# A change to a kernel

A Trainium2 kernel in raw Bass. Each change is traced through the code before it is run; then its result is given, and at the end why.

## The inputs

From the reference program:

~~~python
D_MODEL = 2048
BATCH = 1
SEQ = 256
DEPTH = 1
GDN_HEADS = 8
GDN_HEAD_DIM = 128
GDN_WIDTH = GDN_HEADS * GDN_HEAD_DIM
GDN_CONV = 4
GDN_CHUNK = 64
MOBA_HEADS = 8
MOBA_HEAD_DIM = 128
MOBA_WIDTH = MOBA_HEADS * MOBA_HEAD_DIM
MOBA_BLOCK = 256
MOBA_TOPK = 3
MOBA_QBLOCK = 64
ROPE_THETA = 500000.0
ROPE_DIM = MOBA_HEAD_DIM // 4
D_FF = 5632
FFN_CONV = 3
NORM_EPS = 1e-6
NEG_INF = -1e30
IN_SPLITS = (3 * GDN_WIDTH, GDN_HEADS, GDN_HEADS, GDN_WIDTH, 3 * MOBA_WIDTH, D_MODEL, D_MODEL)
IN_DIM = sum(IN_SPLITS)
DEPTH_2 = 2
D_MIX = D_MODEL
HEAD_DIM = 128
N_HEADS_A = 8
N_HEADS_B = 8
D_A = N_HEADS_A * HEAD_DIM
D_B = N_HEADS_B * HEAD_DIM
IDX_HEADS = 16
IDX_DIM = 64
TOPK_MAX = 256
Q_BLOCK = 128
RET_CHUNK = 128
N_BUCKETS = 32
MAX_EXACT = 16
MAX_DISTANCE = 128
ROPE_BASE = 10000.0
EPS = 1e-6
IN_SIZES = (D_A, HEAD_DIM, HEAD_DIM, D_A, IDX_HEADS * IDX_DIM, IDX_DIM, IDX_HEADS, D_B, D_B, D_B, D_B)
_drawn_inputs = setup_inputs
def setup_inputs(seed=0):
    out = dict(first_inputs(seed))
    for name, value in second_inputs(seed + 1).items():
        if name != "x":
            out[name + "_2"] = value
    return out
def setup_inputs(seed=0):
    import zlib
    import numpy as np
    out = dict(_drawn_inputs(seed))
    spreads = {}
    factors = {'ln1': 4.019,
     'gdn_norm': 7.1,
     'ln2': 3.595,
     'ffn_conv_bias': 6.709,
     'b_mod_2': 2.699,
     'q_norm_gain_2': 8.0,
     'k_norm_gain_2': 8.0,
     'ret_norm_gain_2': 5.429,
     'rel_bias_2': 4.74}
    for name, (base, spread) in spreads.items():
        noise = np.random.default_rng([zlib.crc32(name.encode()), seed]).standard_normal(out[name].shape)
        drawn = base * np.exp(spread * noise) if base else spread * noise
        out[name] = jnp.asarray(drawn.astype(out[name].dtype))
    for name, factor in factors.items():
        out[name] = (out[name] * factor).astype(out[name].dtype)
    return out
~~~

## The kernel

This version passes the check below. Parts that the changes do not touch are left out, as marked.

~~~python
import math
from contextlib import ExitStack
import concourse.bass as bass
from concourse import mybir
import numpy as np
F32 = mybir.dt.float32
BF16 = mybir.dt.bfloat16
F32R = mybir.dt.float32r
I32 = mybir.dt.int32
ALU = mybir.AluOpType
ACT = mybir.ActivationFunctionType
AX = mybir.AxisListType.X
ADD, SUB, MUL, MAX, MIN = ALU.add, ALU.subtract, ALU.mult, ALU.max, ALU.min
D = 2048
S = 256
KT = D // 128
# ... lines 17 to 23 left out
NSTG = 7
NLENT = 24
CH = 1024
SPL = 128.0
# ... lines 28 to 33 left out
C_INV1, C_INV2, C_SG1, C_SG2, C_THR, NCONST = 928, 929, 930, 931, 932, 936
# ... lines 35 to 72 left out
    for hh in range(8):
# ... lines 74 to 83 left out
        self.sem, self.by, self.n, self.at, self.rehearsal = sem, by, 0, {}, True
    def begin(self):
        self.n, self.rehearsal = 0, False
    def step(self, *event):
        self.n += self.by
        self.at[event] = self.n
        return self.sem, self.by
    def after(self, *event):
        return self.sem, self.at.get(event, 1) if self.rehearsal else self.at[event]
class Slot:
    def __init__(self, at, landed=None, last=10 ** 6):
        self.at, self.landed, self.last, self.users = at, landed, last, []
# ... lines 96 to 98 left out
class Job:
    def __init__(self, kind, *at):
        self.kind, self.at, self.buf, self.hold = kind, at, {}, {}
        self.ps = self.block = self.half = None
    def now(self):
        j = Job(self.kind, *self.at)
        j.buf, j.hold, j.ps, j.block, j.half = dict(self.buf), dict(self.hold), self.ps, self.block, self.half
        return j
def mid(a, n):
    return a.unsqueeze(1).to_broadcast([a.shape[0], n, a.shape[1]])
def rep(a, n):
    return a.unsqueeze(2).to_broadcast([a.shape[0], a.shape[1], n])
# ... lines 111 to 115 left out
        program(nc, t, out, ctx)
PAUSES = {
    "xpose": (2, 1, 1), "setup": (2, 1, 1, 1, 1), "rope": (0, 2, 1), "moba": (1, 1, 1, 4, 2, 1, 1),
    "bd": (0, 3, 1), "convq": (0, 1, 1, 3, 2, 1), "convk": (0, 1, 1, 3, 2, 1), "convv": (0, 1, 1),
    "z": (0, 1), "gdn": (2, 1, 1, 1, 2) + 14 * (1,) + (1, 1, 1, 1, 1, 4, 1, 1), "merge": (0, 0, 1, 1),
# ... lines 121 to 126 stand in the diff
    "vt": ["+b -b@vt_act.copy"],
# ... lines 128 to 134 stand in the diff
    "bd": ["", "", "+b -b@bd_dve.gcn"],
    "convq": ["", "", "+z", "", "+b", "-b@conv_act.root", "-z@conv_dve.inv"],
    "convv": ["", "", "+z", "-z@conv_dve.silu"],
    "z": ["+s", "-s@z_dve.silu"],
    "gdn": ["", "+a +b -a@gdn_dve.gl -b@gdn_act.br", "", "+a +b -a@gdn_dve.at3 -b@gdn_dve.qk3",
# ... lines 140 to 164 left out
def program(nc, t, out, ctx):
# ... lines 166 to 168 left out
    def signal(name, by=1):
        SG_[name] = Signal(ctx.enter_context(nc.semaphore(name)), by)
        return SG_[name]
# ... lines 172 to 179 left out
    X, XR = twice("X", [128, 2, D])
    hh, hhi = twice("hh", [128, KT, S])
    hlo = sb("hlo", [128, KT, S], F32R)
    cst = sb("cst", [128, NCONST])
# ... lines 184 to 186 left out
    stg = sb("stg", [128, NSTG, 512])
# ... lines 188 to 202 left out
    ident = cst[:, C_ID:C_ID + 128]
# ... lines 204 to 210 left out
    flat2 = lambda v: v.rearrange("p a s -> p (a s)")
    pair = lambda v: v.rearrange("p (h s) -> p h s", h=2)
    ssq, ssf = sm[:, 0:8], sm[:, 352:360]
    rst, rs2 = sm[:, 8:12], sm[:, 360:364]
    eps_c, eps4_c, eps512_c, eps128_c = (sm[:, i:i + 1] for i in (12, 13, 14, 15))
    bd, gd, bet, gcn = two(sm[:, 16:48]), two(sm[:, 48:64]), two(sm[:, 64:80]), two(sm[:, 80:96])
# ... lines 217 to 224 left out
    gsp, shp = sm[:, 464:480], sm[:, 480:496]
    GQ, GK, GV = carve(0, 8, S), carve(2048, 8, S), carve(4096, 8, S)
    MQ, MK, MV = carve(6144, 8, S), carve(8192, 8, S), carve(10240, 2, GW)
# ... lines 228 to 276 left out
    def col(name, i):
        return VT[:, vec[name] + i:vec[name] + i + 1]
    def cols(name, i, n):
        return VT[:, vec[name] + i:vec[name] + i + n]
    in_x = [signal(f"in_x{i}", 16) for i in range(2)]
    in_const, in_vec0, in_vec, in_rows = (signal(f"in_{n}", 16) for n in ("const", "vec0", "vec", "rows"))
    own = [Slot((ring[:, i, :], ringr[:, i, :]), signal(f"in_ring{i}", 16)) for i in range(R1)]
    own_w1 = [Slot(w1[:, i, :]) for i in range(R2)]
    in_gate = [signal(f"in_gate{i}", 16) for i in range(2)]
    in_x2 = [signal(f"in_again{i}", 16) for i in range(2)]
    in_final, in_bias, in_decay, stored = (signal(n, 16) for n in ("in_final_norm", "in_bias", "in_decay", "stored"))
    in_lent = [signal(f"in_lent{i}", 16) for i in range(NLENT)]
    w1_done, w2_done, gemm = signal("w1_done"), signal("w2_done"), signal("gemm_done")
    mod_dve, modend_pe, modend_dve = signal("mod_dve"), signal("modend_pe"), signal("modend_dve")
# ... lines 291 to 297 stand in the diff
    moba_pe, moba_act, moba_dve = (signal(f"moba_{n}") for n in ("pe", "act", "dve"))
    bd_pe, bd_act, bd_dve = (signal(f"bd_{n}") for n in ("pe", "act", "dve"))
    conv_pe, conv_act, conv_dve = (signal(f"conv_{n}") for n in ("pe", "act", "dve"))
    z_act, z_dve = signal("z_act"), signal("z_dve")
    gdn_pe, gdn_act, gdn_dve, gdn_pool = (signal(f"gdn_{n}") for n in ("pe", "act", "dve", "pool"))
    gb_act, yb_dve = signal("gb_act"), signal("yb_dve")
    merge_act, merge_dve, merge_pool = (signal(f"merge_{n}") for n in ("act", "dve", "pool"))
    resid_dve, half_dve, down_dve = signal("resid_dve"), signal("half_dve"), signal("down_dve")
    up_act, up_dve, up_pool = (signal(f"up_{n}") for n in ("act", "dve", "pool"))
# ... lines 307 to 318 left out
    chunks, blocks, steps = [], [], []
    def add(w, c0, n, kt, orient, x, kind, at, need=None, dup=False, fresh=False, k0=0):
# ... lines 321 to 329 left out
    short, queue = [], []
# ... lines 331 to 334 left out
    slot, held, wslot, wheld, loans = {}, {}, {}, {}, {}
    norm_now, mod_uses, modends = [0], [], []
    def event(text, job):
        s, ev = text.split(".")
        return SG_[s], (ev, *job.at)
# ... lines 340 to 345 stand in the diff
            if seg == 0:
                return [("+", "s"), ("+", "b"), ("-", "s", [(norm_pe, ("bc", n))])]
            u = [("+", f"s{2 * seg - 2}")] if seg <= 8 else [("-", "b", [(norm_dve, ("s", n, 14))])]
            return u + ([("-", f"s{2 * seg - 4}", [(lo, ("lo", n, 2 * seg - 4))])] if seg > 1 else [])
        kinds = USES.get(job.kind, ())
        u = []
        for part in (kinds[seg] if seg < len(kinds) else "").split():
            name, _, given = part[1:].partition("@")
            u.append((part[0], name, [event(g, job) for g in given.split("&")] if given else None))
        return u
    def phase(job, seg):
        for sign, name, *given in uses_of(job, seg):
            pool = free_stages if name[0] in "sz" else free_banks
            if sign == "+":
                take(job, name, pool)
            else:
                pool.append((job.buf[name], given[0]))
        steps.append(("phase", job.now(), seg))
    def inline(kind, *at):
        job = Job(kind, *at)
        for seg in range(len(PAUSES.get(kind, ())) + 1):
            phase(job, seg)
    def enqueue(q, jobs, seg=0):
        q.append([[(j, s, (PAUSES[j.kind] + (0,))[s]) for j in jobs
                   for s in range(seg, len(PAUSES[j.kind]) + (j is jobs[-1]))], 0])
    def step_jobs():
        for q, n in ((short, len(short)), (queue, 2)):
            for line in q[:n]:
# ... lines 374 to 376 left out
                if line[0]:
                    job, seg, pause = line[0].pop(0)
# ... lines 379 to 386 left out
        kind, b, k, m = chunks[j]
# ... lines 388 to 401 left out
    def next_split():
        j = at_split[0]
        while j < len(chunks) and chunks[j][0] == "mod":
            j += 1
        while w1_free and w1_free[0][0].last < j:
            w1_free.pop(0)
        return j if w1_free and j < at_send[0] else None
    def ensure(j):
        while at_split[0] <= min(j, len(chunks) - 1):
# ... lines 411 to 418 stand in the diff
            s, after = raw_free.pop(0)
            j = at_send[0]
            if s.last < j:
                continue
# ... lines 423 to 427 left out
        kind, b, k, m = chunks[j]
# ... lines 429 to 449 left out
    def norm(meanwhile=()):
        for line in xlines:
            while line[0]:
                phase(*line[0].pop(0)[:2])
        xlines.clear()
        job = Job("norm", norm_now[0])
        for seg in range(10):
            phase(job, seg)
            if 2 * seg - 2 in meanwhile:
                ensure(meanwhile[2 * seg - 2])
        norm_now[0] += 1
    def evacuate(b):
        kind, at = b["kind"], b["at"]
# ... lines 463 to 477 left out
        for hf, job in enumerate(jobs):
# ... lines 479 to 493 left out
        if kind in ("resid", "down") or (kind == "oevac" and at[0] == 0):
# ... lines 495 to 506 left out
    def run_block(n, b, j):
# ... lines 508 to 510 left out
        b["clear"] = emptied[n % 2]
        while True:
            kind, cb, k0, m = chunks[j]
            if kind == "mod":
                ring_free(j)
# ... lines 516 to 522 stand in the diff
            ring_free(j)
            j += 1
            if k0 + m == b["kt"]:
                break
            step_jobs()
        emptied[n % 2] = evacuate(b)
        step_jobs()
# ... lines 530 to 551 stand in the diff
        add(W1, 4112 + 512 * blk, 512, KT, "CM", "h0", "rope", ("mq", blk), None if blk else [first_norm], fresh=not blk)
        add(W1, 5136 + 512 * blk, 512, KT, "CM", "h0", "rope", ("mk", blk))
        add(W1, 6160 + 512 * blk, 512, KT, "TM", "h0", "mv", (blk,))
    add(W1, 3072, 16, KT, "TM", "h0", "bd", (), [launch(*[Job("moba", hp) for hp in range(4)])])
    def qkv(blk):
        for kind, c0 in (("q", 0), ("k", 1024), ("v", 2048)):
            add(W1, c0 + 512 * blk, 512, KT, "CM", "h0", "conv", (kind, blk))
# ... lines 559 to 673 left out
    for at, c in puts:
        by.setdefault(at, []).append(c)
    chunks[:] = [x for i, c in enumerate(chunks) for x in (*by.get(i, ()), c)]
    for kind, b, k, m in chunks:
# ... lines 678 to 680 left out
    at = 0
    for n, b in enumerate(blocks):
        at = run_block(n, b, at)
    finish_jobs()
    def hold(e, J, *names):
        for name in names:
            for s, ev in J.hold[name]:
                e.wait_ge(*s.after(*ev))
    def st(J, name):
        return stg_buf[J.buf[name]]
    def pb(J, name):
        return bank[J.buf[name]]
    def normed(n):
        return norm_dve.after("lo", n, KT - 2)
    def x_ready(n, i, j):
        if n == 0:
            return in_x[i].after("x")
        return (resid_dve.after("x", i, j), down_dve.after("g", i, j), o_dve.after("x", 0, i, j))[n - 1]
# ... lines 699 to 719 left out
        kind, b, k, m = chunks[j]
# ... lines 721 to 754 left out
    def sync_program(e):
# ... lines 756 to 762 left out
        def loads(J, seg):
            e.dma_start(alog, t["gdn_a_log"].rearrange("a h -> (a h)").partition_broadcast(128)).then_inc(*in_rows.step("alog"))
            e.dma_start(dtb, t["gdn_dt_bias"].rearrange("a h -> (a h)").partition_broadcast(128)).then_inc(*in_rows.step("dtb"))
            e.dma_start(levf, t["cst"][:, C_LEV:NLOAD].rearrange("p (l n) -> p l n", l=7)).then_inc(*in_rows.step("lev"))
            e.dma_start(pos_i, t["positions"].rearrange("a s -> (a s)").partition_broadcast(128)).then_inc(*in_rows.step("all"))
# ... lines 768 to 770 left out
        def send(j):
# ... lines 772 to 776 left out
            c0 = b["c0"]
            for s, ev in held[j]:
                e.wait_ge(*s.after(*ev))
            if b["dup"]:
                h = n // 2
                e.dma_start(dst[:, :, 0:h], src[:, :, c0:c0 + h]).then_inc(*landed.step("half", j))
                e.dma_start(dst[:, :, h:n], src[:, :, c0:c0 + h]).then_inc(*landed.step("w", j))
            else:
                e.dma_start(dst, src[:, :, c0:c0 + n]).then_inc(*landed.step("w", j))
# ... lines 786 to 802 left out
        def bias(J, seg):
            if seg == 0:
# ... lines 805 to 815 left out
                in_bias.at[("all",)] = in_bias.n
        def oevac(J, seg):
            L, i, blk = J.at
            if L == 1:
                e.wait_ge(*o_dve.after("x", 1, i, blk))
# ... lines 821 to 831 stand in the diff
                send(*a)
            elif what == "phase" and a[0].kind in parts:
                parts[a[0].kind](*a)
        e.wait_ge(*stored.after(1, 3))
    def tensor_program(e):
        def fp(o, l, x, start=True, stop=True):
            return mm(e, o, l, x, start, stop)
# ... lines 839 to 865 left out
        def vt_block(J, name, k):
            n = min(128, VROWS - 128 * k)
            hold(e, J, name)
            e.transpose(pb(J, name)[:, 0:n], vst[0:n, k, :], ident[0:n, 0:n]).then_inc(*vt_pe.step(k))
        def vt(J, seg):
            e.wait_ge(*in_const.after("cst"))
            e.wait_ge(*in_vec0.after("all"))
            vt_block(J, "b", 0)
        def setup(J, seg):
            if seg == 1:
                e.wait_ge(*in_vec.after("all"))
# ... lines 877 to 883 left out
        def x_transposed(J, seg):
            n, j = J.at
            if seg in (1, 2):
                name, k = "ab"[seg - 1], 4 * j + 2 * (seg - 1)
                b = pb(J, name)
                hold(e, J, name)
                for i in range(2):
                    if seg == 1:
                        e.wait_ge(*x_ready(n, i, j))
                    for kk in range(2):
                        q = e.transpose(b[:, 256 * kk + 128 * i:256 * kk + 128 * i + 128],
                                        X[:, i, 128 * (k + kk):128 * (k + kk) + 128], ident)
                q.then_inc(*xpose_pe.step(f"t{seg - 1}", n, j))
        def norm(J, seg):
            n, = J.at
            if seg == 0:
                hold(e, J, "b")
                e.wait_ge(*norm_dve.after("dg", n, 1))
# ... lines 902 to 907 stand in the diff
                hold(e, J, "b")
                e.wait_ge(*rope_act.after("copy", name, hp))
                fp(pb(J, "b")[0:32, :], cst[0:32, C_PERM:C_PERM + 32], st(J, "s")[0:32, :]).then_inc(*rope_pe.step("swap", name, hp))
        def attend(J, L0, L1, sig, need):
# ... lines 912 to 920 left out
        def moba(J, seg):
# ... lines 922 to 946 left out
        def bd_job(J, seg):
# ... lines 948 to 951 left out
        def conv(J, seg):
            if seg == 4 and J.at[0] != "v":
                hold(e, J, "b")
                e.wait_ge(*conv_act.after("sq", *J.at))
# ... lines 956 to 1142 left out
        def modend(J, seg):
            if seg == 1:
# ... lines 1145 to 1147 left out
                if blk < 4:
                    for j in range(8):
                        q = fp(pb(J, "b")[:, j:j + 1], macc[:, 128 * j:128 * j + 128], ones[:, 0:1])
                else:
                    fp(pb(J, "b")[:, :], ones, macc[:, 0:512])
# ... lines 1153 to 1160 stand in the diff
            if what == "gemm":
                gemm_part(*a)
            elif what == "phase" and a[0].kind in parts:
                parts[a[0].kind](*a)
    def scalar_program(e):
        def copy(o, i, scale=1.0):
            return e.activation(o, i, ACT.Copy, scale=scale)
        def fn(o, i, f, bias=None, scale=1.0, acc=None):
# ... lines 1169 to 1172 left out
        def split(j):
# ... lines 1174 to 1178 left out
            copy(wslot[j].at[:, 0:n], slot[j].at[0][:, 0:n], scale=SPL).then_inc(*w1_done.step(j))
        def first(o, x):
            return copy(o, x, scale=1.0 / (SPL + 1.0))
        def block_over(J):
            e.wait_ge(*gemm.after(*J.block["end"]))
        def squares(J, seg):
            n, i, j = J.at
            dst = ssf if n == 4 else ssq
            hold(e, J, "s")
            e.wait_ge(*(down_dve.after("x", i, j) if n == 2 else down_dve.after("g", i, j) if n == 4 else x_ready(n, i, j)))
            fn(st(J, "s"), X[:, i, 512 * j:512 * j + 512], ACT.Square,
               acc=dst[:, 4 * i + j:4 * i + j + 1]).then_inc(*sumsq.step("sq", n, i, j))
        def ahead(J, seg):
            e.wait_ge(*eps_set.after("all"))
# ... lines 1193 to 1197 left out
        def vt(J, seg):
            vt_block(J, "b", 0).then_inc(*vt_act.step("copy", 0))
        def rope_table(dve, mine):
            return
        def setup(J, seg):
# ... lines 1203 to 1210 left out
            if seg == 4:
                e.wait_ge(*in_rows.after("all"))
                copy(lev[:, :, :], levf).then_inc(*setup_act.step("lev"))
                e.wait_ge(*setup_act.after("vt5"))
                fn(gsc, cols("c", 0, 16), ACT.Tanh, scale=0.5).then_inc(*setup_act.step("tanh"))
# ... lines 1216 to 1220 left out
        def rope2(J, seg):
            if seg == 1:
                e.wait_ge(*rope2_dve.after("r"))
                fn(cs[:, 1, :], ROPE2W[3], ACT.Sin).then_inc(*rope2_act.step("sin"))
                e.wait_ge(*rope2_dve.after("a"))
                fn(cs[:, 0, :], ROPE2W[1], ACT.Sin).then_inc(*rope2_act.step("cos"))
# ... lines 1227 to 1234 stand in the diff
                fn(rs2[:, 0:2], rs2[:, 0:2], ACT.Sqrt, bias=eps_c, scale=1.0 / D).then_inc(*rstd_act.step("rootf", n))
        def x_transposed(J, seg):
            n, j = J.at
            if seg in (1, 2):
                k = 4 * j + 2 * (seg - 1)
                e.wait_ge(*xpose_pe.after(f"t{seg - 1}", n, j))
                copy(flat2(hh[:, k:k + 2, :]), pb(J, "ab"[seg - 1])[:, :]).then_inc(*xpose_act.step(f"c{seg - 1}", n, j))
        def norm(J, seg):
            n, = J.at
            if 1 <= seg <= 8:
                k = 2 * seg - 2
                s_ = st(J, f"s{k}")
                e.wait_ge(*norm_dve.after("s", n, k))
                if n < 2:
                    first(flat2(hhi[:, k:k + 2, :]), s_).then_inc(*norm_act.step("hi", n, k))
                else:
                    for kk in range(2):
                        c = k + kk
                        fn(hhi[:, c, :], s_[:, 256 * kk:256 * kk + 256], ACT.Identity, bias=shp[:, c:c + 1], scale=gsp[:, c:c + 1])
# ... lines 1254 to 1259 stand in the diff
                block_over(J)
                copy(st(J, "s"), J.ps[J.half][:, :]).then_inc(*rope_act.step("copy", *J.at))
        def mv(J, seg):
            blk, = J.at
            block_over(J)
# ... lines 1265 to 1279 left out
        def moba(J, seg):
# ... lines 1281 to 1287 left out
            if seg == 4:
                e.wait_ge(*moba_pe.after("pt", hp))
                copy(PT0, pair(pb(J, "c")[:, :])).then_inc(*moba_act.step("pt0", hp))
                copy(PT1, pair(pb(J, "d")[:, 0:256])).then_inc(*moba_act.step("pt1", hp))
            if seg == 5:
# ... lines 1293 to 1296 left out
                first(YBw[0][hp], st(J, "s")).then_inc(*moba_act.step("hi", hp))
        def bd_evac(J, seg):
            if seg == 0:
                block_over(J)
                copy(bd[:, 0, :], J.ps[0][:, 0:16])
                copy(bd[:, 1, :], J.ps[1][:, 0:16]).then_inc(*bd_act.step("copy1"))
            if seg == 1:
                e.wait_ge(*bd_act.after("copy1"))
                fn(bet, bd[:, :, 0:8], ACT.Tanh, scale=0.5).then_inc(*bd_act.step("tanh"))
                e.wait_ge(*bd_dve.after("abs"))
                fn(tB, tB, ACT.Exp, scale=-1.0).then_inc(*bd_act.step("exp"))
# ... lines 1308 to 1310 left out
            if seg == 2:
                e.wait_ge(*bd_dve.after("gcn"))
                fn(eg, gcn, ACT.Exp, scale=-1.0).then_inc(*bd_act.step("eg"))
        def conv(J, seg):
# ... lines 1315 to 1323 left out
            if seg == 2:
                d = {"q": GQ, "k": GK, "v": GV}[kind][:, 2 * hp:2 * hp + 2, :]
                hold(e, J, "z")
                e.wait_ge(*conv_dve.after("conv", *J.at))
                fn(st(J, "z"), flat2(d), ACT.Tanh, scale=0.5).then_inc(*conv_act.step("tanh", *J.at))
# ... lines 1329 to 1332 left out
            if seg == 5 and kind != "v":
                e.wait_ge(*conv_pe.after("sum", *J.at))
                fn(st(J, "z")[:, 0:4], pb(J, "b")[:, 0:4], ACT.Sqrt, bias=eps512_c if kind == "q" else eps4_c,
                   scale=128.0 if kind == "q" else 1.0).then_inc(*conv_act.step("root", *J.at))
# ... lines 1337 to 1450 left out
        def bias(J, seg):
            if seg > 0 and seg % 3 == 0:
                i = seg // 3 - 1
                qt, kb = ((0, 0), (1, 0), (1, 1))[i // 4]
                dst, c0 = B0 if qt == 0 else B1, 128 * kb + 8 * (i % 4)
# ... lines 1456 to 1491 left out
        def qn(J, seg):
            L, hp = J.at
            if seg == 0:
# ... lines 1495 to 1497 left out
                copy(flat2(QA[:, 2 * hp:2 * hp + 2, :]), J.ps[J.half][:, :], scale=col("qn", L)).then_inc(*qn_act.step("copy", L, hp))
            if seg == 3:
                e.wait_ge(*qn_pe.after("sum", L, hp))
                fn(st(J, "s")[:, 0:4], pb(J, "b")[:, 0:4], ACT.Sqrt, bias=eps128_c, scale=128.0).then_inc(*qn_act.step("root", L, hp))
        def sparse(J, seg):
# ... lines 1503 to 1508 left out
            if seg == 4:
                e.wait_ge(*sp_pe.after("pt", L, hp))
                copy(PT0, pair(pb(J, "c")[:, :])).then_inc(*sp_act.step("pt0", L, hp))
                copy(PT1, pair(pb(J, "d")[:, 0:256])).then_inc(*sp_act.step("pt1", L, hp))
            if seg == 5:
                e.wait_ge(*sp_pe.after("pv", L, hp))
                copy(flat2(YAF[:, 2 * hp:2 * hp + 2, :]), pb(J, "f")[:, :]).then_inc(*sp_act.step("out", L, hp))
# ... lines 1516 to 1521 left out
        def retain(J, seg):
# ... lines 1523 to 1533 left out
            if seg == 3:
                mean, var, rs = (ret_sm[hp][:, 4 * i:4 * i + 4] for i in range(3))
                e.wait_ge(*ret_act.after("var", L, hp))
                fn(rs, var, ACT.Sqrt, bias=eps_c, scale=1.0 / 128).then_inc(*ret_act.step("root", L, hp))
# ... lines 1538 to 1542 left out
        def glu(J, seg):
            L, ab, hp = J.at
            if seg == 0:
                hold(e, J, "z")
                block_over(J)
                fn(st(J, "z"), J.ps[J.half][:, :], ACT.Tanh, scale=0.5).then_inc(*glu_act.step("tanh", *J.at))
            if seg == 2:
                e.wait_ge(*glu_pool.after("y", *J.at))
# ... lines 1551 to 1558 stand in the diff
        for what, *a in steps:
            if what == "split":
                split(*a)
            elif what == "phase" and a[0].kind in parts:
                parts[a[0].kind](*a)
    def vector_program(e):
        def tt(o, a, b, op):
            return e.tensor_tensor(o, a, b, op)
        def ts(o, a, s1, op0, s2=None, op1=None):
            if op1 is None:
                return e.tensor_scalar(o, a, s1, None, op0)
            return e.tensor_scalar(o, a, s1, s2, op0, op1)
        def stt(o, a, s, b, op0, op1):
            return e.scalar_tensor_tensor(o, a, s, b, op0, op1)
        def red(o, a, op):
            return e.tensor_reduce(o, a, AX, op)
        def split(j):
# ... lines 1576 to 1578 left out
            stt(rounded[:, 0:n], raw[:, 0:n], SPL + 1.0, wslot[j].at[:, 0:n], MUL, SUB).then_inc(*w2_done.step(j))
        def second(o, x, x1):
            return stt(o, x1, -SPL, x, MUL, ADD)
        def mod_part(j):
# ... lines 1583 to 1587 left out
            for kk in range(m):
                k = k0 + kk
                if k == 0:
# ... lines 1591 to 1593 left out
                    ts(a, w[:, 0, :], c2[:, 0:1], MUL).then_inc(*mod_dve.step("k", L, blk, k))
                else:
                    e.wait_ge(*mod_dve.after("k", L, blk, k - 1))
                    stt(a, w[:, kk, :], c2[:, k:k + 1], a, MUL, ADD).then_inc(*mod_dve.step("k", L, blk, k))
        def modend(J, seg):
# ... lines 1599 to 1610 left out
        def rope_table(sig, act_sig, posint, inv, sgn, work):
# ... lines 1612 to 1614 left out
            ts(a, posf, inv, MUL).then_inc(*sig.step("a0"))
            e.wait_ge(*sig.after("a0"))
            ts(n_, a, 1.0 / (2 * math.pi), MUL, 12582912.0, ADD).then_inc(*sig.step("n0"))
            e.wait_ge(*sig.after("n0"))
            ts(n_, n_, 12582912.0, SUB).then_inc(*sig.step("t0"))
            for i, c in enumerate(TWO_PI):
                e.wait_ge(*sig.after(f"t{i}"))
                stt(r_, n_, -c, r_ if i else a, MUL, ADD).then_inc(*sig.step(f"t{i + 1}"))
            e.wait_ge(*sig.after("t4"))
            ts(r_, r_, math.pi, MIN, -math.pi, MAX).then_inc(*sig.step("r"))
            e.wait_ge(*sig.after("r"))
            ts(a, r_, math.pi / 2, ADD).then_inc(*sig.step("a1"))
            e.wait_ge(*sig.after("a1"))
            ts(n_, a, math.pi, ALU.is_gt, -2 * math.pi, MUL).then_inc(*sig.step("n1"))
# ... lines 1629 to 1631 left out
            ts(a, a, math.pi, MIN, -math.pi, MAX).then_inc(*sig.step("a"))
            e.wait_ge(*act_sig.after("sin"))
            ts(cs[:, 1, :], cs[:, 1, :], sgn, MUL).then_inc(*sig.step("sin"))
        def setup(J, seg):
            if seg == 4:
                e.wait_ge(*setup_act.after("tanh"))
                stt(c2, gsc, 1.0, cols("c", 0, 16), ADD, MUL).then_inc(*setup_dve.step("c2a"))
                e.wait_ge(*setup_dve.after("c2a"))
                ts(c2, c2, 0.5, MUL).then_inc(*setup_dve.step("c2"))
            if seg == 5:
                e.wait_ge(*in_rows.after("all"))
                rope_table(setup_dve, setup_act, pos_i, cst[:, C_INV1:C_INV1 + 1], cst[:, C_SG1:C_SG1 + 1], ROPE1W)
        def rope2(J, seg):
            if seg == 1:
                e.wait_ge(*in_bias.after("all"))
                e.wait_ge(*normed(1))
# ... lines 1648 to 1654 stand in the diff
            if n == 2:
                red(rs2[:, 0:2], two(ssf), ADD).then_inc(*rstd_dve.step("f0", n))
                e.wait_ge(*rstd_dve.after("f0", n))
                tt(rs2[:, 0:2], rs2[:, 0:2], rst[:, 2:4], MUL).then_inc(*rstd_dve.step("f1", n))
                e.wait_ge(*rstd_dve.after("f1", n))
                tt(rs2[:, 0:2], rs2[:, 0:2], rst[:, 2:4], MUL).then_inc(*rstd_dve.step("f2", n))
                e.wait_ge(*rstd_act.after("rootf", n))
                e.reciprocal(rs2[:, 2:4], rs2[:, 0:2]).then_inc(*rstd_dve.step("finv", n))
                e.wait_ge(*rstd_dve.after("finv", n))
                e.tensor_copy(rs2[:, 0:2], rst[:, 2:4]).then_inc(*rstd_dve.step("old", n))
                e.wait_ge(*rstd_dve.after("old", n))
                tt(rst[:, 2:4], rst[:, 2:4], rs2[:, 2:4], MUL).then_inc(*rstd_dve.step("both", n))
            if n >= 2:
                L = n - 2
                e.wait_ge(*modend_dve.after("out", L, 3))
                stt(gsc, modcm[:, L, 16:32], 1.0, cols("ng", 16 * L, 16), ADD, MUL).then_inc(*rstd_dve.step("gain0", n))
                e.wait_ge(*rstd_dve.after("gain0", n))
# ... lines 1672 to 1689 stand in the diff
                k = 2 * seg - 2
                s_ = st(J, f"s{k}")
# ... lines 1692 to 1704 stand in the diff
            if seg > 1:
                k = 2 * seg - 4
                e.wait_ge(*norm_act.after("hi", n, k))
                second(flat2(hlo[:, k:k + 2, :]), st(J, f"s{k}"), flat2(hhi[:, k:k + 2, :])).then_inc(*norm_dve.step("lo", n, k))
        def rope(J, seg):
# ... lines 1710 to 1712 left out
            d, s_ = (MQ if name == "mq" else MK)[:, 2 * hp:2 * hp + 2, :], st(J, "s")
            if seg == 1:
# ... lines 1715 to 1717 left out
                tt(d, pair(s_), mid(cs[:, 0, :], 2), MUL).then_inc(*rope_dve.step("cos", name, hp))
            if seg == 2:
# ... lines 1720 to 1722 left out
                tt(z, pair(pb(J, "b")[0:32, :]), mid(cs[0:32, 1, :], 2), MUL).then_inc(*rope_dve.step("sin", name, hp))
                e.wait_ge(*rope_dve.after("sin", name, hp))
                tt(d[0:32, :, :], d[0:32, :, :], z, ADD).then_inc(*rope_dve.step("sum", name, hp))
        def softmax(seg, L0, L1, mcol, rcol, sig, exp_done, scale, at, bias):
            if seg == 0:
                red(mcol[:, 0:2], L0, MAX).then_inc(*sig.step("max0", *at))
                red(mcol[:, 2:4], L1, MAX).then_inc(*sig.step("max1", *at))
                e.wait_ge(*sig.after("max1", *at))
                ts(mcol, mcol, -scale, MUL).then_inc(*sig.step("neg", *at))
# ... lines 1732 to 1734 left out
        def moba(J, seg):
# ... lines 1736 to 1738 left out
            if seg == 0:
# ... lines 1740 to 1742 left out
                tt(L0, pair(pb(J, "a")[:, 0:256]), mid(causal0, 2), ADD).then_inc(*moba_dve.step("m0", hp))
                tt(L1, pair(pb(J, "b")[:, :]), mid(causal, 2), ADD).then_inc(*moba_dve.step("m1", hp))
# ... lines 1745 to 1749 left out
            if seg == 6:
                e.wait_ge(*moba_act.after("hi", hp))
                second(YBw[1][hp], st(J, "s"), YBw[0][hp]).then_inc(*moba_dve.step("lo", hp))
        def bd_job(J, seg):
            if seg == 1:
                e.wait_ge(*bd_act.after("tanh"))
                ts(bet, bet, 1.0, ADD, 0.5, MUL).then_inc(*bd_dve.step("bet"))
                e.wait_ge(*in_rows.after("all"))
                tt(tA, bd[:, :, 8:16], mid(dtb, 2), ADD).then_inc(*bd_dve.step("z"))
                e.wait_ge(*bd_dve.after("z"))
                ts(tB, tA, -1.0, MUL).then_inc(*bd_dve.step("neg"))
# ... lines 1761 to 1763 left out
                ts(tA, tA, 0.0, MAX).then_inc(*bd_dve.step("pos"))
# ... lines 1765 to 1768 left out
                stt(gd, tA, -1.0, mid(alog, 2), MUL, MUL).then_inc(*bd_dve.step("g"))
            if seg == 2:
                e.wait_ge(*bd_pe.after("sum"))
                ts(gcn, two(pb(J, "b")[:, 0:16]), -1.0, MUL).then_inc(*bd_dve.step("gcn"))
                e.wait_ge(*bd_act.after("eg"))
                tt(beg, bet[:, 1, :], eg[:, 1, :], MUL).then_inc(*bd_dve.step("beg"))
        def conv(J, seg):
# ... lines 1776 to 1890 left out
        def merge(J, seg):
            blk, hf = J.at
            if seg == 1:
                s_ = st(J, "s")
# ... lines 1895 to 1901 left out
        def resid(J, seg):
            i, blk = J.at
            xs = X[:, i, 512 * blk:512 * blk + 512]
# ... lines 1905 to 1907 left out
        def half(J, seg):
            i, blk, part = J.at
            xs = X[:, i, 512 * blk:512 * blk + 512]
# ... lines 1911 to 1914 left out
        def down(J, seg):
            i, blk = J.at
            xs = X[:, i, 512 * blk:512 * blk + 512]
# ... lines 1918 to 1966 left out
        def scalex(J, seg):
            if seg < 8:
                i, j = seg // 4, seg % 4
                xs = X[:, i, 512 * j:512 * j + 512]
# ... lines 1971 to 2048 left out
        def rot(J, seg):
            L, name, hp = J.at
            if seg == 1:
# ... lines 2052 to 2060 left out
                tt(d, pair(J.ps[J.half][:, :]), mid(cs[:, 0, :], 2), MUL).then_inc(*rot_dve.step("m", *J.at))
        def retain(J, seg):
# ... lines 2063 to 2066 left out
            s_, t_ = st(J, "s"), st(J, "z")
            mean, var, rs = (ret_sm[hp][:, 4 * i:4 * i + 4] for i in range(3))
            sv = s_.rearrange("p (u d) -> p u d", u=4)
            if seg == 0:
# ... lines 2071 to 2073 left out
                tt(pair(s_), pair(pb(J, "a")[:, :]), DM[:, h0:h0 + 2, 0:256], MUL).then_inc(*ret_dve.step("s0", L, hp))
                tt(pair(t_[:, 0:256]), pair(pb(J, "b")[:, 0:256]), DM[:, h0:h0 + 2, 0:128], MUL).then_inc(*ret_dve.step("s1", L, hp))
            if seg == 2:
                e.wait_ge(*ret_act.after("out", L, hp))
                ts(mean, mean, -1.0 / 128, MUL).then_inc(*ret_dve.step("mean", L, hp))
                e.wait_ge(*ret_dve.after("mean", L, hp))
                tt(sv, sv, rep(mean, 128), ADD).then_inc(*ret_dve.step("x", L, hp))
            if seg == 4:
# ... lines 2082 to 2084 left out
                tt(sv, sv, rep(var, 128), MUL).then_inc(*ret_dve.step("y", L, hp))
        def glu(J, seg):
            L, ab, hp = J.at
            if seg == 0:
                z = st(J, "z")
                e.wait_ge(*glu_act.after("tanh", *J.at))
                stt(z, z, 1.0, J.ps[J.half][:, :], ADD, MUL).then_inc(*glu_dve.step("silu", *J.at))
            if seg == 3:
                e.wait_ge(*glu_act.after("hi", *J.at))
                second(Y2w[ab][1][hp], st(J, "z"), Y2w[ab][0][hp]).then_inc(*glu_dve.step("lo", *J.at))
        def oevac(J, seg):
            L, i, blk = J.at
            xs, s_ = X[:, i, 512 * blk:512 * blk + 512], st(J, "s")
            hold(e, J, "s")
            e.wait_ge(*gemm.after(*J.block["end"]))
            e.wait_ge(*modend_dve.after("out", L, 4 + blk // 2))
            stt(s_, J.ps[i][:, :], 0.5, GB[:, 512 * blk:512 * blk + 512], MUL, MUL).then_inc(*o_dve.step("e", L, i, blk))
            e.wait_ge(*o_dve.after("e", L, i, blk))
            tt(xs, xs, s_, ADD).then_inc(*o_dve.step("x", L, i, blk))
# ... lines 2104 to 2110 stand in the diff
                 "retain": retain, "glu": glu, "oevac": oevac}
        for what, *a in steps:
            if what == "split":
                split(*a)
            elif what == "mod":
                mod_part(*a)
            elif what == "phase" and a[0].kind in parts:
                parts[a[0].kind](*a)
    def pool_program(e):
        def tt(o, a, b, op):
            return e.tensor_tensor(o, a, b, op)
        def gdn(J, seg):
            bt, = J.at
            G = Gdn(bt)
            if seg == 3:
                e.wait_ge(*gdn_dve.after("at3", bt))
                e.wait_ge(*gdn_act.after("br", bt))
                tt(flat2(G.AT), flat2(G.AT), flat2(G.PP), MUL).then_inc(*gdn_pool.step("at", bt))
# ... lines 2129 to 2133 left out
            if seg == 5 or (seg % 2 == 1 and 7 <= seg <= 15):
# ... lines 2135 to 2137 left out
                e.memset(flat2(G.PP), 0.0).then_inc(*gdn_pool.step(f"zero{l}", bt))
# ... lines 2139 to 2142 left out
        def merge(J, seg):
            blk, hf = J.at
            if seg == 1:
                s_, k = st(J, "s"), 4 * blk + 2 * hf
                e.wait_ge(*merge_dve.after("gate", blk, hf))
                e.wait_ge(*yb_dve.after(f"y{hf}", blk))
                tt(s_, s_, flat2(GBT[:, k:k + 2, :]), ADD).then_inc(*merge_pool.step("sum", blk, hf))
        def up(J, seg):
            val, j, hf = J.at
            if seg == 1 and val:
                z = st(J, "z")
                e.wait_ge(*up_dve.after("conv", *J.at))
                e.wait_ge(*up_dve.after("silu", 0, j, hf))
                tt(z, z, flat2(SG[:, 2 * hf:2 * hf + 2, :]), MUL).then_inc(*up_pool.step("mul", *J.at))
        def bias(J, seg):
# ... lines 2158 to 2161 left out
            if seg % 3 == 1 and seg < 37:
# ... lines 2163 to 2166 left out
                tt(REL, mid(PQR[:, 128 * qt:128 * qt + 128], 8),
                   rep(PKC[:, 32 * kb + 8 * jh:32 * kb + 8 * jh + 8], 128), ADD).then_inc(*bias_pool.step(f"rel{i}"))
        def indexer(J, seg):
            L, = J.at
            if 1 <= seg <= 7:
# ... lines 2172 to 2175 left out
                tt(a0, a0, pair(st(J, "s")[:, 0:256]), ADD).then_inc(*idx_pool.step(f"g0{seg}", L))
                tt(a1, a1, pair(st(J, "z")), ADD).then_inc(*idx_pool.step(f"g1{seg}", L))
        def kn(J, seg):
            if seg == 1:
                s_, z = st(J, "s")[:, 0:256], st(J, "z")[:, 0:256]
# ... lines 2181 to 2200 left out
        def glu(J, seg):
            L, ab, hp = J.at
# ... lines 2203 to 2207 left out
        parts = {"gdn": gdn, "merge": merge, "upv": up,
# ... lines 2209 to 2254 left out
~~~

## The check

Each version is built for the chip and then run in the instruction-level simulator with its race detector on. The run must end, and the outputs must be finite and agree with the reference within bounds. A version can fail by a data race, a semaphore race, a deadlock, NaN or inf, wrong values, a read of memory that it has not written, or a refusal by the build. The simulator fills memory that was never written with NaN and refuses most reads of bytes that still belong to an earlier tile.

## Change 1, to the kernel above

~~~diff
--- before.py
+++ after.py
@@ -121,6 +121,7 @@
     "upg": (0, 1, 1), "upv": (0, 1, 1), "bias": (6,) + 12 * (2, 3, 1), "rope2": (12, 1), "modend": (3,),
     "scalex": 8 * (1,), "indexer": 13 * (1,), "kn": (0, 3, 2, 1), "qn": (0, 1, 2, 1),
     "sparse": (1, 1, 1, 4, 2, 1), "rot": (0, 1), "retain": (2, 2, 2, 1, 3, 1, 1), "glu": (0, 1, 1),
+    "first": 9 * (1,),
 }
 USES = {
     "sumsq": ["+s -s@sumsq.sq"],
@@ -128,7 +129,6 @@
     "setup": ["", "+a -a@setup_act.vt1 +b -b@setup_act.vt2", "+a -a@setup_act.vt3 +b -b@setup_act.vt4",
               "+a -a@setup_act.vt5"],
     "xpose": ["", "+a -a@xpose_act.c0", "+b -b@xpose_act.c1"],
-    "xpose0": ["", "+a -a@xpose_dve.c0", "+b -b@xpose_dve.c1"],
     "rope": ["+s", "", "+b +z -b@rope_dve.sin -s@rope_dve.cos&rope_pe.swap -z@rope_dve.sum"],
     "moba": ["+a +b -a@moba_dve.m0 -b@moba_dve.m1", "", "", "+s", "-s@moba_pe.pt +c +d -c@moba_act.pt0 -d@moba_act.pt1",
              "+f -f@moba_act.out +s", "-s@moba_dve.lo"],
@@ -291,7 +291,7 @@
     eps_set, sumsq, vt_pe, vt_act = signal("eps_set"), signal("sumsq"), signal("vt_pe"), signal("vt_act")
     rstd_dve, rstd_act = signal("rstd_dve"), signal("rstd_act")
     norm_pe, norm_dve, norm_act = (signal(f"norm_{n}") for n in ("pe", "dve", "act"))
-    xpose_pe, xpose_act, xpose_dve = (signal(f"xpose_{n}") for n in ("pe", "act", "dve"))
+    xpose_pe, xpose_act = (signal(f"xpose_{n}") for n in ("pe", "act"))
     setup_pe, setup_act, setup_dve = (signal(f"setup_{n}") for n in ("pe", "act", "dve"))
     rope_pe, rope_act, rope_dve = (signal(f"rope_{n}") for n in ("pe", "act", "dve"))
     mv_act = signal("mv_act")
@@ -340,6 +340,14 @@
     def take(job, name, pool):
         job.buf[name], job.hold[name] = pool.pop(0)
     def uses_of(job, seg):
+        if job.kind == "first":
+            if seg == 0:
+                return [("+", "s")]
+            k, u = 2 * seg - 2, []
+            if seg <= 8:
+                u = [("+", f"b{k}"), ("+", f"s{k}"), ("-", f"b{k}", [(norm_dve, ("s", 0, k)), (norm_act, ("hi", 0, k))])]
+            return u + ([("-", f"s{k - 2}", [(norm_dve, ("lo", 0, k - 2))])] if seg > 1 else
+                        []) + ([("-", "s", [(norm_pe, ("x", 0, 14))])] if seg == 9 else [])
         if job.kind == "norm":
             n, = job.at
             lo = norm_dve
@@ -411,8 +419,8 @@
             assert next_split() is not None
             split_chunk(at_split[0])
             at_split[0] += 1
-    def look_ahead():
-        while next_split() is not None:
+    def look_ahead(most):
+        while next_split() is not None and next_split() <= most:
             ensure(next_split())
     def send_all():
         while at_send[0] < len(chunks) and raw_free:
@@ -516,7 +524,7 @@
                 j += 1
                 continue
             assert cb is b
-            look_ahead()
+            look_ahead(j + 2 if b is blocks[0] else len(chunks))
             assert at_split[0] > j
             steps.append(("gemm", j))
             b["end"] = (j,)
@@ -530,22 +538,24 @@
         return j
     W1 = t["w_in"][0]
     def first_norm():
+        inline("ahead")
         for i in range(2):
-            for j in range(4):
+            for j in range(4 - 2 * i):
                 inline("sumsq", 0, i, j)
         inline("vt", 0)
-        for j in range(4):
-            job = Job("xpose0", 0, j)
-            phase(job, 1)
-            phase(job, 2)
-            if j == 1:
-                inline("rstd", 0)
+        inline("rstd", 0)
         inline("loads")
-        norm({0: 0, 2: 1, 6: 2, 8: 3, 12: 4})
+        job = Job("first", 0)
+        for seg in range(4):
+            phase(job, seg)
+            if seg in (1, 2):
+                ensure(seg - 1)
+        norm_now[0] += 1
+        enqueue(short, [job], 4)
         enqueue(short, [Job("setup")])
         for i in range(4):
             lend(f"X{i}", (flat2(X), flat2(XR)), CH * i, "raw" if i else "w1", b_gb[i],
-                 [(xpose_pe, ("t1", 0, 3)), (sumsq, ("sq", 0, 1, 3))])
+                 [(norm_pe, ("x", 0, 14)), (sumsq, ("sq", 0, 1, 1)), (rstd_dve, ("q", 3))])
     def launch(*jobs):
         return lambda: [enqueue(queue, [j]) for j in jobs]
     for blk in range(2):
@@ -821,11 +831,10 @@
                 e.dma_start(out[0, 128 * i:128 * i + 128, 512 * blk:512 * blk + 512],
                             X[:, i, 512 * blk:512 * blk + 512]).then_inc(*stored.step(i, blk))
         e.dma_start(X[:, 0, :], t["x"][0, 0:128, :]).then_inc(*in_x[0].step("x"))
-        e.dma_start(cst[:, :], t["cst"][:, 0:NCONST]).then_inc(*in_const.step("cst"))
         for name, src in list(zip(vec, vecs))[:3]:
             load_vec(vec[name], src, in_vec0, name)
         in_vec0.at[("all",)] = in_vec0.n
-        e.dma_start(X[:, 1, :], t["x"][0, 128:256, :]).then_inc(*in_x[1].step("x"))
+        e.dma_start(cst[:, :], t["cst"][:, 0:NCONST]).then_inc(*in_const.step("cst"))
         parts = {"loads": loads, "final": final, "decay": decay_mask, "gate": gate, "bias": bias, "oevac": oevac}
         for what, *a in steps:
             if what == "send":
@@ -902,6 +911,17 @@
                 for i in range(2):
                     q = fp(pb(J, "b")[:, 128 * i:128 * i + 128], ones, st(J, "s")[:, 128 * i:128 * i + 128])
                 q.then_inc(*norm_pe.step("bc", n))
+        def first_norm(J, seg):
+            if 1 <= seg <= 8:
+                k = 2 * seg - 2
+                b = pb(J, f"b{k}")
+                hold(e, J, f"b{k}")
+                e.wait_ge(*norm_dve.after("dg", 0, 1))
+                for kk in range(2):
+                    for i in range(2):
+                        q = fp(b[:, 256 * kk + 128 * i:256 * kk + 128 * i + 128],
+                               X[:, i, 128 * (k + kk):128 * (k + kk) + 128], st(J, "s")[:, 128 * i:128 * i + 128])
+                q.then_inc(*norm_pe.step("x", 0, k))
         def rope(J, seg):
             name, hp = J.at
             if seg == 2:
@@ -1153,8 +1173,8 @@
                     hold(e, J, "c")
                     q = fp(pb(J, "c")[:, :], ones, macc[:, 512:1024])
                 q.then_inc(*modend_pe.step("sum", L, blk))
-        parts = {"vt": vt, "setup": setup, "xpose": x_transposed, "xpose0": x_transposed, "norm": norm, "rope": rope,
-                 "moba": moba, "bd": bd_job,
+        parts = {"vt": vt, "setup": setup, "xpose": x_transposed, "first": first_norm, "norm": norm,
+                 "rope": rope, "moba": moba, "bd": bd_job,
                  "convq": conv, "convk": conv, "gdn": gdn, "bias": bias, "indexer": indexer, "kn": kn, "qn": qn,
                  "sparse": sparse, "retain": retain, "modend": modend}
         for what, *a in steps:
@@ -1227,8 +1247,6 @@
         def rstd(J, seg):
             n, = J.at
             e.wait_ge(*rstd_dve.after("sum", n))
-            if n == 0:
-                e.wait_ge(*eps_set.after("all"))
             fn(rst[:, 0:2], rst[:, 0:2], ACT.Sqrt, bias=eps_c, scale=1.0 / D).then_inc(*rstd_act.step("root", n))
             if n == 2:
                 e.wait_ge(*rstd_dve.after("f2", n))
@@ -1254,6 +1272,15 @@
                         q = fn(s_[:, 256 * kk:256 * kk + 256], s_[:, 256 * kk:256 * kk + 256], ACT.Identity,
                                bias=modcm[:, n - 2, c:c + 1], scale=gsc[:, c:c + 1])
                     q.then_inc(*norm_act.step("hi", n, k))
+        def first_norm(J, seg):
+            if 1 <= seg <= 8:
+                k = 2 * seg - 2
+                e.wait_ge(*norm_pe.after("x", 0, k))
+                if k == 0:
+                    e.wait_ge(*norm_dve.after("gain", 0))
+                for kk in range(2):
+                    q = copy(hhi[:, k + kk, :], pb(J, f"b{k}")[:, 256 * kk:256 * kk + 256], scale=gsp[:, k + kk:k + kk + 1])
+                q.then_inc(*norm_act.step("hi", 0, k))
         def rope(J, seg):
             if seg == 0:
                 hold(e, J, "s")
@@ -1551,8 +1578,9 @@
                 if ab == "a":
                     e.wait_ge(*ret_pe.after("sv", L, 1))
                 first(Y2w[ab][0][hp], st(J, "z")).then_inc(*glu_act.step("hi", *J.at))
+        e.dma_start(X[:, 1, :], t["x"][0, 128:256, :]).then_inc(*in_x[1].step("x"))
         parts = {"sumsq": squares, "ahead": ahead, "vt": vt, "setup": setup, "rope2": rope2, "rstd": rstd,
-                 "xpose": x_transposed, "norm": norm, "rope": rope, "mv": mv, "moba": moba, "bd": bd_evac, "convq": conv,
+                 "xpose": x_transposed, "first": first_norm, "norm": norm, "rope": rope, "mv": mv, "moba": moba, "bd": bd_evac, "convq": conv,
                  "convk": conv, "convv": conv, "z": z_evac, "gdn": gdn, "gb": gb, "merge": merge, "upg": up, "upv": up,
                  "bias": bias, "ki": ki, "wi": wi_evac, "qi": qi, "va": va, "vb": vb, "kn": kn, "qn": qn,
                  "sparse": sparse, "rot": rot, "retain": retain, "glu": glu}
@@ -1648,7 +1676,15 @@
                 rope_table(rope2_dve, rope2_act, PQR, cst[:, C_INV2:C_INV2 + 1], cst[:, C_SG2:C_SG2 + 1], ROPE2W)
         def rstd(J, seg):
             n, = J.at
-            e.wait_ge(*sumsq.after("sq", 4 if n == 2 else n, 1, 3))
+            if n == 0:
+                e.wait_ge(*in_x[1].after("x"))
+                for j in (2, 3):
+                    s_ = stg[:, j, :]
+                    tt(s_, X[:, 1, 512 * j:512 * j + 512], X[:, 1, 512 * j:512 * j + 512], MUL).then_inc(*rstd_dve.step("x", j))
+                    e.wait_ge(*rstd_dve.after("x", j))
+                    red(ssq[:, 4 + j:5 + j], s_, ADD).then_inc(*rstd_dve.step("q", j))
+                e.wait_ge(*rstd_dve.after("q", 3))
+            e.wait_ge(*sumsq.after("sq", 4 if n == 2 else n, 1, 3 if n else 1))
             red(rst[:, 0:2], two(ssq), ADD).then_inc(*rstd_dve.step("sum", n))
             e.wait_ge(*rstd_act.after("root", n))
             e.reciprocal(rst[:, 2:4], rst[:, 0:2]).then_inc(*rstd_dve.step("inv", n))
@@ -1672,18 +1708,27 @@
                 ts(gsp, gsc, 1.0 / (SPL + 1.0), MUL)
                 ts(shp, modcm[:, L, 0:16], 1.0 / (SPL + 1.0), MUL).then_inc(*rstd_dve.step("gain", n))
             e.wait_ge(*rstd_dve.after("gain" if n >= 2 else "inv", n))
-        def x_transposed(J, seg):
-            n, j = J.at
-            if seg in (1, 2):
-                k = 4 * j + 2 * (seg - 1)
-                e.wait_ge(*xpose_pe.after(f"t{seg - 1}", n, j))
-                e.tensor_copy(flat2(hh[:, k:k + 2, :]), pb(J, "ab"[seg - 1])[:, :]).then_inc(*xpose_dve.step(f"c{seg - 1}", n, j))
+        def first_norm(J, seg):
+            if seg == 0:
+                hold(e, J, "s")
+                e.wait_ge(*in_const.after("cst"))
+                for i in range(2):
+                    ts(st(J, "s")[:, 128 * i:128 * i + 128], ident, rst[:, 2 + i:3 + i], MUL).then_inc(*norm_dve.step("dg", 0, i))
+                e.wait_ge(*vt_act.after("copy", 0))
+                ts(gsp, cols("ln1", 0, 16), 1.0 / (SPL + 1.0), MUL).then_inc(*norm_dve.step("gain", 0))
+            if 1 <= seg <= 8:
+                k = 2 * seg - 2
+                hold(e, J, f"s{k}")
+                e.wait_ge(*norm_pe.after("x", 0, k))
+                tt(pair(st(J, f"s{k}")), pair(pb(J, f"b{k}")[:, :]), rep(cols("ln1", k, 2), 256), MUL).then_inc(*norm_dve.step("s", 0, k))
+            if seg > 1:
+                k = 2 * seg - 4
+                e.wait_ge(*norm_act.after("hi", 0, k))
+                second(flat2(hlo[:, k:k + 2, :]), st(J, f"s{k}"), flat2(hhi[:, k:k + 2, :])).then_inc(*norm_dve.step("lo", 0, k))
         def norm(J, seg):
             n, = J.at
             if seg == 0:
                 hold(e, J, "s")
-                if n == 0:
-                    e.wait_ge(*in_const.after("cst"))
                 for i in range(2):
                     ts(st(J, "s")[:, 128 * i:128 * i + 128], ident, rst[:, 2 + i:3 + i], MUL).then_inc(*norm_dve.step("dg", n, i))
             if 1 <= seg <= 8:
@@ -1692,13 +1737,11 @@
                 hold(e, J, f"s{k}")
                 if k == 0:
                     e.wait_ge(*norm_pe.after("bc", n))
-                    if n == 0:
-                        e.wait_ge(*vt_act.after("copy", 0))
-                e.wait_ge(*(xpose_act if n else xpose_dve).after(f"c{k % 4 // 2}", n, k // 4))
+                e.wait_ge(*xpose_act.after(f"c{k % 4 // 2}", n, k // 4))
                 bc = pb(J, "b")[:, 0:256]
                 if n < 2:
                     for kk in range(2):
-                        q = stt(s_[:, 256 * kk:256 * kk + 256], hh[:, k + kk, :], col(("ln1", "ln2")[n], k + kk), bc, MUL, MUL)
+                        q = stt(s_[:, 256 * kk:256 * kk + 256], hh[:, k + kk, :], col("ln2", k + kk), bc, MUL, MUL)
                 else:
                     q = tt(pair(s_), hh[:, k:k + 2, :], mid(bc, 2), MUL)
                 q.then_inc(*norm_dve.step("s", n, k))
@@ -2104,7 +2147,7 @@
         for i, v in enumerate((EPS, 4 * EPS, 512 * EPS, 128 * EPS)):
             q = e.memset(sm[:, 12 + i:13 + i], v)
         q.then_inc(*eps_set.step("all"))
-        parts = {"modend": modend, "setup": setup, "rope2": rope2, "rstd": rstd, "xpose0": x_transposed, "norm": norm,
+        parts = {"modend": modend, "setup": setup, "rope2": rope2, "rstd": rstd, "first": first_norm, "norm": norm,
                  "rope": rope, "moba": moba, "bd": bd_job, "convq": conv, "convk": conv, "convv": conv, "z": z_silu,
                  "gdn": gdn, "yb": yb, "merge": merge, "resid": resid, "half": half, "down": down, "upg": up, "upv": up, "bias": bias,
                  "scalex": scalex, "indexer": indexer, "kn": kn, "qn": qn, "sparse": sparse, "rot": rot,
~~~

### Trace

1. Hunks in order.
- PAUSES gains "first": nine ones. USES loses "xpose0"; signal xpose_dve goes.
- uses_of gains "first": stage s, banks b0..b14, stages s0..s14.
- look_ahead takes a bound, j + 2 in the first block.
- first_norm: six sumsq jobs instead of eight, rstd before the norm, segments 0 to 3 inline, the rest queued. The X loan conditions change.
- sync: constants move behind vectors; the load of X[:, 1] moves to the ScalarE queue.
- PE: new first_norm, matmuls of X against diag(rstd) into b{k}.
- ScalarE: eps wait removed from rstd; new first_norm writes hhi from b{k}.
- VectorE: rstd(0) squares two slices of X into stg 2 and 3; new first_norm; norm loses its n == 0 branches.

2. PAUSES and queueing. "first" has segments 0 to 9. Segments 0..3 run inline, so PE fills k = 0, 2, 4 and VectorE emits "lo" for k = 0 (seg 2) and k = 2 (seg 3). `enqueue(short, [job], 4)` holds segments 4..9. If a chunk covers two k tiles (CH = 1024 over 512 columns), chunk 0 needs lo 0, chunk 1 lo 2, chunk 2 lo 4. Does chunk 2 wait for a PE segment placed behind it? lo 4 is emitted in seg 4, behind VectorE's wait for x 6; the matmul for k = 4 is in seg 3 and the one for k = 6 in seg 4, so PE's seg 4 must stand ahead of chunk 2. One segment per `step_jobs()` keeps pace. The pause arithmetic and the gemm waits are left out, so only the intended pattern can be stated.

3. uses_of by hand. seg 0: take s. seg 1: take b0, s0, release b0 on norm_dve s0 and norm_act hi0. seg 2: take b2, s2, release b2 and, with lo 0, s0. seg 8: b14, s14, release s12. seg 9: k = 16, release s14 and then s on norm_pe x 14. Every taken buffer is returned, on its last reader.

4. look_ahead. In the first block it splits up to j + 2, so the assertion `at_split[0] > j` needs chunk j split. The bound permits that; the inline ensure(0) and ensure(1) cover the start. It only limits ScalarE and VectorE work ahead. Slot availability rests on omitted lines.

5. Loans of X. Readers of X in the first norm are Square on ScalarE (last is sq 0,1,1), VectorE squares (last x 3, followed by q 3) and the PE matmuls (last x 14). The loan lists exactly those three. ScalarE finished its earlier squares before the signalled one, since its queue is strict FIFO; the former code relied on the same signal form with sq 0,1,3. Closed by `[(norm_pe, ("x", 0, 14)), (sumsq, ("sq", 0, 1, 1)), (rstd_dve, ("q", 3))]`.

6. DMA moves. X[:, 1] uses in_x[1], its own semaphore, now incremented by one DMA from the ScalarE queue. The issue stands before the ScalarE step loop, so no square waits for a DMA behind it. The constants keep in_const. DMAs from SP and ACT both work with plain copies. No fault.

7. Eps. `inline("ahead")` now precedes everything and its ScalarE body has `e.wait_ge(*eps_set.after("all"))`. The root follows on that engine, so the removed wait is covered.

8. VectorE rstd(0). It waits only `e.wait_ge(*in_x[1].after("x"))`, then for j = 2 writes `s_ = stg[:, j, :]`, the raw stage 2, and later stage 3. Who else writes these? The sumsq jobs take a stage from the pool with `pool.pop(0)` and append it on release. With NSTG = 7 and a pool in the order 0..6 the six jobs get 0, 1, 2, 3, 4, 5: Square for (0,0,2) writes stage 2 and for (0,0,3) stage 3. The pool's initial order is left out, but if it is just the seven stages in any order, six of seven are used, so at least one of 2 and 3 is hit.
Does anything order VectorE behind those squares? The sumsq wait, `e.wait_ge(*sumsq.after("sq", ... 3 if n else 1))`, stands after both tt/red pairs. No hold is called, because rstd takes no stage. in_x[1] is the arrival of the second half of X; the squares of row 0 wait for in_x[0]. So ScalarE's Square output and VectorE's product are unordered writes to one stage, and `red` could sum the wrong squares. A data race.

9. Values and totals of that sum. ssq columns 0..3 and 4, 5 come from ScalarE, 6 and 7 from red. The [P, 1] output is a legal VectorE reduction. Each VectorE read-after-write has its wait on "x" and "q". Complete apart from step 8.

10. PE first_norm. It waits for norm_dve "dg" 1, after VectorE waited for in_const and read rst. X[:, 1] is covered: VectorE's in_x[1] wait precedes dg. X[:, 0] is covered through the sumsq wait, whose ScalarE squares waited for in_x[0]. The output fills 512 fp32 of one bank, four groups of 128 columns each with start and stop: nothing accumulates across them, so clearing bits harms no group.

11. Readers of b{k}. VectorE: `e.wait_ge(*norm_pe.after("x", 0, k))`, then `tt(pair(st(J, f"s{k}")), pair(pb(J, f"b{k}")[:, :]), ...)`. ScalarE: `e.wait_ge(*norm_pe.after("x", 0, k))`, then two copies from `pb(J, f"b{k}")`. Is one held for the other? At k = 0 ScalarE also waits for "gain" 0, which VectorE signals before its read of b0, so that does not order it behind the read. For k = 2..14 ScalarE waits for norm_pe alone. VectorE does not wait for norm_act hi k before its read; its segment k wait on "hi" concerns k - 2, after the read. Both engines are released by the same matmul increment and read all 128 partitions of one bank. The Trainium skill's PSUM page says ScalarE and VectorE reading one bank and quadrant together raise PSUM_COLLISION, reads against reads included, and that readers mostly get wrong data. In the old norm ScalarE waited for norm_dve "s" and read only the stage. Nothing orders the pair here, on any of eight trips.

12. Arithmetic of first_norm. hi = x·ln1/129 and s = x·ln1, then lo = s − 128·hi: the same split as `first` and `second`. gsp is written after vt_act copy 0, before VectorE's own reads of ln1 columns; ScalarE gets it through "gain". Values are right when timing is benign. The removed norm branches served only n == 0, and `col("ln2", ...)` serves n == 1.

13. Weighing. Step 8 is met first in time: unordered writes to stages 2 and 3, certain unless the pool holds other buffers. Step 11 is a bank conflict visible entirely in printed lines, on every k. Both fall in the same class. The open scheduling question of step 2 appears sound. A data race is forecast.

Verdict before the run: it fails with a data race (chance of passing: 6 in 100).

### Result

The version failed with a data race.

~~~text
RaceCondition: Single-core race (core 0)
WRITE(stg) without proper synchronization with prior op WRITE(stg) which is Activation instruction #5, but this WRITE is only synchronized with Activation instructions through #0.
Prior Instruction I-16225 : ACT Activation wait:S[in_x0]>=16 out=[dt.float32@stg_set+1024:[[3584, 128], [1, 512]], dt.float32@sm_set+2:[[512, 128], [1, 1]]] in=[dt.float32@X_set+1024:[[4096, 128], [1, 512]], 0, 1, 0] func=ActivationFunctionType.Square  update:S[sumsq]++1
Current Instruction I-20369 : DVE TensorTensor wait:S[in_x1]>=16 out=[dt.float32@stg_set+1024:[[3584, 128], [1, 512]]] in=[dt.float32@X_set+3072:[[4096, 128], [1, 512]], dt.float32@X_set+3072:[[4096, 128], [1, 512]]] op=AluOpType.mult  update:S[rstd_dve]++1
~~~

## Trying a fix

Step 8 found it: I-16225, the Activation Square on X+1024, and I-20369, the DVE product of X+3072, both write stg+1024, stage 2. VectorE waited only for in_x1 and had seen Activation through #0. Step 11's unordered reads of one bank are ordered too.

~~~diff
--- before.py
+++ after.py
@@ -1277,6 +1277,5 @@
                 k = 2 * seg - 2
                 e.wait_ge(*norm_pe.after("x", 0, k))
-                if k == 0:
-                    e.wait_ge(*norm_dve.after("gain", 0))
+                e.wait_ge(*norm_dve.after("s", 0, k))
                 for kk in range(2):
                     q = copy(hhi[:, k + kk, :], pb(J, f"b{k}")[:, 256 * kk:256 * kk + 256], scale=gsp[:, k + kk:k + kk + 1])
@@ -1678,4 +1677,5 @@
             n, = J.at
             if n == 0:
+                e.wait_ge(*sumsq.after("sq", 0, 1, 1))
                 e.wait_ge(*in_x[1].after("x"))
                 for j in (2, 3):
~~~

The sixth square's count puts every Square before both borrowed stages are written, whichever stages the pool gave out. Waiting for "s" of the same k also covers "gain" and separates the bank's two readers. VectorE waits only for "hi" of k - 2 after it signals "s", so no cycle arises. The remaining risk is a fault behind the first one, likely in the queueing or the left-out stage order. Chance of passing: 83 in 100.

The patched version passed the check.

The run confirms that the message's race is gone with both waits in place; the patched version was not run on a chip. The `sumsq` wait cures the race but gives up the overlap of VectorE's two products with the last squares, and `rstd` still names stages 2 and 3 without taking them from the pool. That no other job holds them then rests on the order of the jobs in `first_norm`, where each `sumsq` job has returned its stage before `rstd`. The bank wait was not tested alone, so the run does not prove it.

## Why change 1 failed

The deciding rule is that a write to a stage must be ordered, by a wait or a chain of waits, after the stage's earlier uses on other engines. It comes from the code's own `hold` scheme and the Trainium skill's overview, by which engines run independently unless a semaphore orders them. Before the change these squares were `sumsq` jobs on ScalarE, which took their stages from the pool and called `hold`.

A chip could be harmed too: a late Square may overwrite the product before `red` reads it, giving a wrong norm (not run).

The trace in hindsight. The forecast was right, and step 8 decided it. The message settles the left-out pool order for stage 2; the clash on stage 3 is likely but unnamed. Step 11's separate fault, ScalarE and VectorE both reading `b{k}` after the same `norm_pe` event, was not reported. The run therefore does not settle step 13's claim that both faults fall in the same class. In the patched version ScalarE waits for `norm_dve` "s" of the same k, so its copies follow VectorE's read. By the Trainium skill's PSUM page such paired reads of one bank and quadrant raise PSUM_COLLISION; on this kernel that is not run. Steps 2 and 4 rested partly on left-out lines.

To carry over. When a change moves work to another engine and names a scratch stage by index, check which job used that stage last, even if the planner has already returned it to the pool, and whether the new write is ordered after that use by a wait or a chain of waits; a wait on the input's arrival does not cover the output.
